# A change to a kernel

A Trainium2 kernel in raw Bass. Each change is traced through the code before it is run; then its result is given, and at the end why.

## The inputs

From the reference program:

~~~python
D_MODEL = 1024
BATCH = 1
SEQ = 512
DEPTH = 1
CHUNK = 64
HEAD_DIM = 64
D_MIX = D_MODEL
LRU_WIDTH = D_MIX // 2
LRU_BLOCKS = LRU_WIDTH // HEAD_DIM
LRU_BLOCK_DIM = LRU_WIDTH // LRU_BLOCKS
CONV_WIDTH = 4
LRU_C = 8.0
SWA_HEADS = D_MIX // 4 // HEAD_DIM
SWA_KV_HEADS = max(SWA_HEADS // 2, 1)
SWA_GROUP = SWA_HEADS // SWA_KV_HEADS
SWA_WIDTH = SWA_HEADS * HEAD_DIM
WINDOW = 128
SWA_NW = WINDOW // CHUNK
SB_HEADS = D_MIX // 4 // HEAD_DIM
SB_WIDTH = SB_HEADS * HEAD_DIM
SB_BLOCK = 128
SPLIT_SIZES = (LRU_WIDTH, LRU_WIDTH, SWA_WIDTH, SWA_KV_HEADS * HEAD_DIM, SWA_KV_HEADS * HEAD_DIM, SB_WIDTH, SB_WIDTH, SB_WIDTH)
PROJ_WIDTH = sum(SPLIT_SIZES)
NUM_BUCKETS = 32
MAX_DISTANCE = 128
N_EXPERTS = 32
TOP_K = 4
D_EXPERT = D_MODEL
SWIGLU_ALPHA = 1.702
SWIGLU_LIMIT = 7.0
MOE_BLOCK = 256
DN_ALPHA = (2 * DEPTH) ** 0.25
DN_BETA = (8 * DEPTH) ** -0.25
LN_EPS = 1e-5
RMS_EPS = 1e-6
kernel_name = 'hybrid_lru_swa_stickbreak_moe_deepnorm'
def setup_inputs(seed: int = 0) -> dict:
    key = jax.random.key(seed)
    k = jax.random.split(key, 32)
    L, D = DEPTH, D_MODEL
    def nrm(i, shape, scale):
        return scale * jax.random.normal(k[i], shape, jnp.float32)
    u = jax.random.uniform(k[31], (L, LRU_WIDTH), jnp.float32, 0.9, 0.999)
    a0 = u ** (1.0 / LRU_C)
    lru_lambda = jnp.log(a0) - jnp.log1p(-a0)
    return {
        'x': nrm(0, (BATCH, SEQ, D), 1.0),
        'ln_in_g': 1.0 + nrm(1, (D,), 0.02),
        'ln_in_b': nrm(2, (D,), 0.02),
        'rel_bias': nrm(3, (NUM_BUCKETS, SWA_HEADS), 0.5),
        'w_in': nrm(4, (L, D, PROJ_WIDTH), D ** -0.5),
        'b_in': nrm(5, (L, PROJ_WIDTH), 0.01),
        'conv_w': nrm(6, (L, CONV_WIDTH, LRU_WIDTH), CONV_WIDTH ** -0.5),
        'conv_b': nrm(7, (L, LRU_WIDTH), 0.01),
        'w_rg_a': nrm(8, (L, LRU_BLOCKS, LRU_BLOCK_DIM, LRU_BLOCK_DIM), LRU_BLOCK_DIM ** -0.5),
        'b_rg_a': nrm(9, (L, LRU_WIDTH), 0.01),
        'w_rg_x': nrm(10, (L, LRU_BLOCKS, LRU_BLOCK_DIM, LRU_BLOCK_DIM), LRU_BLOCK_DIM ** -0.5),
        'b_rg_x': nrm(11, (L, LRU_WIDTH), 0.01),
        'lru_lambda': lru_lambda,
        'sinks': nrm(12, (L, SWA_HEADS), 0.5),
        'grp_gain': 1.0 + nrm(13, (L, D_MIX), 0.02),
        'w_out': nrm(14, (L, D_MIX, D), DN_BETA * D_MIX ** -0.5),
        'b_out': nrm(15, (L, D), 0.01),
        'ln1_g': 1.0 + nrm(16, (L, D), 0.02),
        'ln1_b': nrm(17, (L, D), 0.02),
        'w_router': nrm(18, (L, D, N_EXPERTS), D ** -0.5),
        'b_router': nrm(19, (L, N_EXPERTS), 0.01),
        'w_exp_in': nrm(20, (L, N_EXPERTS, D, 2 * D_EXPERT), D ** -0.5),
        'b_exp_in': nrm(21, (L, N_EXPERTS, 2 * D_EXPERT), 0.01),
        'w_exp_out': nrm(22, (L, N_EXPERTS, D_EXPERT, D), DN_BETA * D_EXPERT ** -0.5),
        'b_exp_out': nrm(23, (L, N_EXPERTS, D), 0.01),
        'ln2_g': 1.0 + nrm(24, (L, D), 0.02),
        'ln2_b': nrm(25, (L, D), 0.02),
    }
def setup_inputs(seed=0):
    import zlib
    import numpy as np
    out = dict(_drawn_inputs(seed))
    spreads = {}
    factors = {'b_rg_a': 24.066,
     'b_rg_x': 8.0,
     'sinks': 7.746,
     'grp_gain': 3.163,
     'b_out': 3.976,
     'b_router': 3.049,
     'b_exp_in': 8.0,
     'b_exp_out': 8.0,
     'ln2_g': 8.094,
     'ln2_b': 7.99}
    for name, (base, spread) in spreads.items():
        noise = np.random.default_rng([zlib.crc32(name.encode()), seed]).standard_normal(out[name].shape)
        drawn = base * np.exp(spread * noise) if base else spread * noise
        out[name] = jnp.asarray(drawn.astype(out[name].dtype))
    for name, factor in factors.items():
        out[name] = (out[name] * factor).astype(out[name].dtype)
    return out
~~~

## The kernel

This version passes the check below. Parts that the changes do not touch are left out, as marked.

~~~python
import math
from contextlib import ExitStack
import concourse.bass as bass
import numpy as np
from concourse import mybir
F32 = mybir.dt.float32
F32R = mybir.dt.float32r
BF16 = mybir.dt.bfloat16
I32 = mybir.dt.int32
ALU = mybir.AluOpType
ACT = mybir.ActivationFunctionType
AX = mybir.AxisListType
P = 128
SEQ = 512
D = 1024
NT = SEQ // P
KD = D // P
LRU_TILES = 4
# ... lines 19 to 26 left out
ALPHA_DN = 2.0 ** 0.25
LN_EPS = 1e-5
# ... lines 29 to 40 left out
RAW = 12
PARTS = 4
CW = 2048
MIX_CHUNKS = 13
IN_CHUNKS = KD
# ... lines 46 to 54 left out
AHEAD = min(PARTS - 1, OUT_CHUNKS)
# ... lines 56 to 62 stand in the diff
C_ONES = C_STRICT + P
# ... lines 64 to 69 left out
C_EPS = C_NEG_DUMP + 1
NCONST = C_EPS + 1
V_BIN = 0
# ... lines 73 to 78 left out
V_SINK = V_GAIN + 8
V_LNG = V_SINK + 2
V_LNB = V_LNG + KD
# ... lines 82 to 115 left out
GROUPS = [(512, (0, 1, 2, 3)), (256, (4, 5)), (256, (6, 7))]
def jobs(*names):
    return [("job", name) for name in names]
# ... lines 119 to 132 stand in the diff
        def sem(name):
            return ctx.enter_context(nc.semaphore(name))
        def sb(name, shape, dt=F32, where=ctx):
            return where.enter_context(nc.sbuf_tensor(name, shape, dt))
        def dram(name, shape, dt=F32):
            return nc.dram_tensor(name, shape, dt, kind="Internal").ap()
        h1_dram = dram("h1_dram", [SEQ, D])
        acc_dram = dram("acc_dram", [SEQ + P, D])
        rel_dram = dram("rel_dram", [4, CHUNK, NREL])
        bias_dram = dram("bias_dram", [E, 4, 3, 512], BF16)
# ... lines 143 to 148 stand in the diff
        gate_parts = sb("gate_parts", [P, NT, 3, E + 1], BF16)
        count = sb("count", [P, E])
        limit = sb("limit", [P, 1])
        gated_limit = sb("gated_limit", [P, 1])
        dst_row = sb("dst_row", [P, BEHIND + 1], I32)
        slot = sb("slot", [P, BEHIND + 1, 2])
        ident = cst[:, C_ID:C_ID + P]
        tri = cst[:, C_TRI:C_TRI + P]
        strict = cst[:, C_STRICT:C_STRICT + P]
        ones = cst[:, C_ONES:C_ONES + P]
        mix = ExitStack()
        def mb(name, shape, dt=F32):
# ... lines 161 to 174 stand in the diff
        band = mb("band", [P, 2, P])
        band0 = mb("band0", [P, 2, P])
        tmp = mb("tmp", [P, SEQ])
        stats = mb("stats", [P, NT, 2, 6])
        mv = mb("mv", [P, NT, 2])
        rstd = mb("rstd", [P, NT])
# ... lines 181 to 207 left out
        best = mb("best", [P, NT])
# ... lines 209 to 215 stand in the diff
            n = int(np.prod(shape))
            part = spare[:, used:used + n]
            used += n
            assert used <= spare.shape[1]
# ... lines 220 to 223 left out
        xc = in_slots(LRU_TILES, SEQ)
        sbk = in_slots(2, SEQ)
        kdup = in_slots(2, CHUNK + SEQ)
        vdup = in_slots(NT, 2, P)
        vshift = in_slots(NT, 2, P)
        zl = in_slots(2, KALL)
# ... lines 230 to 236 stand in the diff
        squares += [sbk[:, c, :] for c in range(2)]
# ... lines 238 to 244 stand in the diff
        first_set = sem("first_set")
        param_in = sem("param_in")
        rel_in, row_in, wide_in = sem("rel_in"), sem("row_in"), sem("wide_in")
        rel_ready, rel_copied, rel_out = sem("rel_ready"), sem("rel_copied"), sem("rel_out")
        band_in = sem("band_in")
        zeroed = sem("zeroed")
# ... lines 251 to 257 stand in the diff
        job_ready, job_copied = sem("job_ready"), sem("job_copied")
# ... lines 259 to 274 left out
        h1T_ready, h1T_copied = sem("h1T_ready"), sem("h1T_copied")
# ... lines 276 to 281 left out
        def wide(v):
            return bass.AP(tensor=v.tensor, offset=v.offset, ap=[[0, P], [1, D]])
        w_in, w_out = t["w_in"], t["w_out"]
        def mixer_chunk(g):
            if g < 9:
                src, c = w_in, WIN_ORDER[g]
            else:
                src, c = w_out, g - 9
            return src[:, 256 * c:256 * c + 256].rearrange("(k p) n -> p k n", p=P)
        def stream(turn, c0):
            return c0 + EXP_CHUNKS * turn
# ... lines 293 to 299 stand in the diff
                for i in range(NT):
                    sp.dma_start(x[:, i, :], t["x"][P * i:P * i + P, :]).then_inc(x_in[i], 16)
# ... lines 302 to 327 stand in the diff
                    sp.dma_start(bias_dram[:, :, m, :], bias_parts[E * m:E * m + E, :].rearrange("e (n c) -> e n c", n=4))\
                      .then_inc(table_out, 16)
# ... lines 330 to 336 stand in the diff
                    sp.wait_ge(acc_scaled, i + 1)
                    sp.dma_start(acc_dram[P * i:P * i + P, :], scaled[i]).then_inc(acc_out, 16)
                sp.dma_start(acc_dram[SEQ:SEQ + P, :], scaled_pad).then_inc(acc_out, 16)
# ... lines 340 to 343 left out
            def _(act):
                act.dma_start(vec[:, :], t["channel_params"]).then_inc(param_in, 16)
                act.dma_start(cst[:, :], t["constants"]).then_inc(cst_in, 16)
                act.wait_ge(first_set, 1)
# ... lines 348 to 359 stand in the diff
                def job(name):
                    n = JOB[name]
                    bank = psum[:, n % 4, :]
                    act.wait_ge(job_ready, n + 1)
                    kind, c = name[:-1], int(name[-1]) if name[-1].isdigit() else 0
                    if kind == "bq":
                        for b in range(2):
                            r = slice(64 * b, 64 * b + 64)
                            last = act.activation(sbq[r, 2 * c + b, :], bank[r, :], ACT.Identity, scale=0.125,
                                                  bias=q8[r, 2 + c:3 + c])
                    elif kind == "bk":
                        last = act.activation(sbk[:, c, :], bank, ACT.Identity,
                                              bias=vec[:, V_BIN + 14 + c:V_BIN + 15 + c])
# ... lines 373 to 377 left out
                    elif kind == "sq":
                        for b in range(2):
                            r = slice(64 * b, 64 * b + 64)
                            last = act.activation(qbd[r, c, :, 64 * b:64 * b + 64],
                                                  bank[r, :].rearrange("p (c q) -> p c q", c=NCH), ACT.Identity,
                                                  scale=0.125, bias=q8[r, c:c + 1])
                    elif name == "sk":
                        for j in range(2):
                            r = slice(64 * j, 64 * j + 64)
# ... lines 387 to 392 stand in the diff
                    elif kind == "x":
                        last = act.activation(conv_in[:, c, 3:3 + SEQ], bank, ACT.Identity,
                                              bias=vec[:, V_BIN + c:V_BIN + c + 1])
                    elif kind == "g":
                        last = act.activation(y[:, c, :], bank, ACT.Gelu_apprx_tanh,
                                              bias=vec[:, V_BIN + 4 + c:V_BIN + 5 + c])
# ... lines 399 to 401 left out
                    elif kind == "q":
                        last = act.activation(rms[c], bank, ACT.Sqrt, scale=1.0 / GROUPS[c][0],
                                              bias=cst[:, C_EPS:C_EPS + 1])
# ... lines 405 to 415 left out
                    last.then_inc(job_copied, 1)
# ... lines 417 to 419 left out
                for what, n in STEPS:
# ... lines 421 to 429 stand in the diff
                        act.wait_ge(rel_copied, 1)
                        act.dma_start(rel_dram, rel_sb[:, None, :].broadcast_to([4, CHUNK, NREL])).then_inc(rel_out, 16)
                    elif what == "z":
# ... lines 433 to 443 left out
                        act.activation(lg, lg, ACT.Ln, bias=1.0).then_inc(z_logs, 1)
# ... lines 445 to 447 left out
                    elif what == "a" and n % 2:
                        act.wait_ge(av_ready, n // 2 + 1)
                        act.activation(y[:, 6 + n // 2, :], psum[:, 7, :], ACT.Copy).then_inc(av_copied, 1)
                    elif what == "lru" and n == 0:
# ... lines 452 to 456 left out
                        for c in range(LRU_TILES):
                            if c == 0:
                                act.drain()
                                act.wait_ge(conv_ready, LRU_TILES)
                                act.wait_ge(job_ready, JOB["r7"] + 1)
                            act.activation(conv_in[:, c, 0:SEQ], t_a[:, c, :], ACT.Tanh, scale=pos_hs[:, c:c + 1],
                                           bias=pos_hs[:, c:c + 1])
                            act.drain()
                            act.activation(t_a[:, c, :], t_a[:, c, :], ACT.Exp, scale=neg_hs[:, c:c + 1],
                                           bias=neg_hs[:, c:c + 1]).then_inc(lru_exp, 1)
                    elif what == "lru" and n == 1:
                        for c in range(LRU_TILES):
                            act.wait_ge(lru_om, c + 1)
                            act.activation(conv_in[:, c, 0:SEQ], conv_in[:, c, 0:SEQ], ACT.Sqrt,
                                           scale=0.25).then_inc(lru_sqrt, 1)
                    elif what == "window":
# ... lines 473 to 476 left out
                        for j in range(2):
                            last = act.activation(esink[:, 8 * j:8 * j + 8], nmx[:, 8 * j:8 * j + 8], ACT.Exp,
                                                  bias=vec[:, V_SINK + j:V_SINK + j + 1])
                        last.then_inc(win_exp, 1)
                        load_biases(0)
                    elif what == "squares":
                        act.drain()
                        for c in GROUPS[n][1]:
                            if n == 0:
                                act.wait_ge(lru_out, c + 1)
                            act.activation(squares[c], y[:, c, :], ACT.Square).then_inc(y_sq, 1)
                act.wait_ge(bsrc_free, 1)
                load_biases(1)
                act.dma_start(gain_b, wide(t["ln1_g"])).then_inc(ln1_in, 16)
                act.dma_start(shift_b, wide(t["ln1_b"])).then_inc(ln1_in, 16)
                for i in range(NT + 1):
                    if i < NT:
# ... lines 494 to 499 stand in the diff
                                       ACT.Copy).then_inc(h1T_copied, 1)
# ... lines 501 to 505 left out
            def _(pool):
# ... lines 507 to 510 left out
                pool.memset(conv_in[:, :, 0:3], 0.0)
# ... lines 512 to 526 stand in the diff
                    pool.tensor_copy(parts, bsrc)
                    for m in range(1, 3):
                        for k in range(m, 3):
                            rows = slice(E * k, E * k + E)
                            pool.drain()
                            pool.tensor_tensor(bsrc[rows, :], bsrc[rows, :], parts[rows, :], ALU.subtract)
                            pool.drain()
                            last = pool.tensor_copy(parts[rows, :], bsrc[rows, :])
                    last.then_inc(bsrc_free, 1)
                    pool.drain()
                for h in range(4):
                    pool.wait_ge(w_exp, h + 1)
                    for b in range(NT):
                        blk = z[:, KOFF[b]:KOFF[b] + P]
# ... lines 541 to 548 stand in the diff
                pool.memset(scaled_pad, 0.0)
                for i in range(NT):
                    pool.wait_ge(h1_ready, i + 1)
                    pool.tensor_scalar(scaled[i], x[:, i, :], ALPHA_DN, None, ALU.mult).then_inc(acc_scaled, 1)
            @block.vector
# ... lines 554 to 563 stand in the diff
                        dve.bn_stats(stats[:, i, n, :], x[:, i, 512 * n:512 * n + 512])
# ... lines 565 to 575 stand in the diff
                dve.tensor_tensor(sp_a[:, :], sp_b[:, :], lam, ALU.max).then_inc(small_ready, 1)
                dve.tensor_scalar(sp_d[:, :], lam, -1.0, 0.0, ALU.mult, ALU.max)
                dve.tensor_scalar(q8[:, 0:2], vec[:, V_BIN + 8:V_BIN + 10], 0.125, None, ALU.mult)
                dve.tensor_scalar(q8[:, 2:4], vec[:, V_BIN + 12:V_BIN + 14], 0.125, None, ALU.mult)
# ... lines 580 to 603 left out
                def group_norm(g):
                    dve.wait_ge(job_copied, JOB[f"q{g}"] + 1)
                    dve.reciprocal(rms[g], rms[g])
                    dve.drain()
                    for c in GROUPS[g][1]:
# ... lines 609 to 614 stand in the diff
                        dve.drain()
# ... lines 616 to 619 left out
                    elif what == "s":
                        dve.wait_ge(sums_ready, n + 1)
                        dve.tensor_tensor(z[:, 0:512], z[:, 0:512], psum[:, 4, :], ALU.subtract)
                        z2 = z[:, 512:KALL].rearrange("p (b s) -> p b s", b=2)
                        dve.tensor_tensor(z2, z2, psum[:, 5:7, 0:384], ALU.subtract).then_inc(sums_used, 1)
                    elif (what, n) == ("job", "sk"):
# ... lines 626 to 633 stand in the diff
                        c = int(n[1])
                        dve.wait_ge(job_copied, JOB[n] + 1)
                        dve.tensor_scalar(xc[:, c, :], conv_in[:, c, 0:SEQ], vec[:, V_CONVW + c:V_CONVW + c + 1],
                                          vec[:, V_CONVB + c:V_CONVB + c + 1], ALU.mult, ALU.add)
# ... lines 638 to 643 left out
                    elif what == "window":
# ... lines 645 to 648 left out
                        dve.wait_ge(job_copied, JOB["w3"] + 1)
# ... lines 650 to 677 left out
                    elif what == "lru" and n == 1:
# ... lines 679 to 682 left out
                        for c in range(LRU_TILES):
                            dve.tensor_tensor_scan(xc[:, c, :], t_a[:, c, :], t_x[:, c, :], 0.0, ALU.mult, ALU.add)
                    elif what == "lru" and n == 2:
                        dve.wait_ge(job_copied, JOB["g3"] + 1)
                        for c in range(LRU_TILES):
# ... lines 688 to 699 stand in the diff
                        dve.tensor_tensor(r, r, psum[:, 2 * (i % 2) + n, :], ALU.add).then_inc(out_added, 1)
# ... lines 701 to 703 left out
                    dve.bn_aggr(mv[:, i, :], stats[:, i, :, :])
                    dve.drain()
                    dve.tensor_scalar(rstd[:, i:i + 1], mv[:, i, 1:2], LN_EPS, None, ALU.add).then_inc(var1_ready, 1)
# ... lines 707 to 713 left out
                    dve.tensor_tensor(x[:, i, :], x[:, i, :], shift_b, ALU.add).then_inc(h1_ready, 1)
# ... lines 715 to 732 left out
                dve.tensor_tensor(left[:, :, :], logit, top[:, :, 0:1].broadcast_to([P, NT, E]),
                                  ALU.subtract).then_inc(top_ready, 1)
# ... lines 735 to 788 left out
            def _(pe):
                pe.wait_ge(cst_in, 16)
                for i in range(NT):
                    pe.wait_ge(xn_ready, i + 1)
                    for k in range(KD):
                        last = pe.transpose(psum[:, k, P * i:P * i + P], x[:, i, P * k:P * k + P], ident)
                        if i == NT - 1:
                            last.then_inc(hT_ready, 1)
                chunk_of = {name: (g, half) for g, names in enumerate(IN_JOBS) for half, name in enumerate(names)}
                def job(name):
                    n = JOB[name]
                    bank = psum[:, n % 4, :]
                    if n >= 4:
# ... lines 802 to 808 stand in the diff
                        return
                    if name[0] == "w":
# ... lines 811 to 815 left out
                        last.then_inc(job_ready, 1)
                        return
                    if name[0] == "q":
                        g = int(name[1])
                        tiles = GROUPS[g][1]
# ... lines 821 to 823 left out
                        last.then_inc(job_ready, 1)
                        return
                    if name[0] == "t":
# ... lines 827 to 829 left out
                        last.then_inc(job_ready, 1)
                        return
                    if name[0] == "v":
                        pe.wait_ge(vshift_ready, 1)
                        pe.wait_ge(job_copied, JOB[f"t{name[1]}"] + 1)
                        for i in range(4):
                            m = 4 * int(name[1]) + i
                            j, c = divmod(m, NCH)
                            v = (vdup[:, c // 2, j, :] if c % 2 else vshift[:, c // 2, j, :])
# ... lines 839 to 861 stand in the diff
                    if h:
# ... lines 863 to 878 left out
                def values(h):
                    pe.wait_ge(w_ready, h + 1)
                    pe.wait_ge(job_copied, JOB["bv1"] + 1)
# ... lines 882 to 888 left out
                for what, n in STEPS:
                    if what == "job":
                        job(n)
                    elif what == "rel":
                        pe.wait_ge(rel_in, 16)
                        pe.wait_ge(hT_copied, KD)
# ... lines 895 to 900 left out
                    elif what == "a":
                        values(n)
                def project(i):
                    if i >= 2:
                        pe.wait_ge(out_added, 2 * (i - 1))
# ... lines 906 to 912 stand in the diff
                            last = pe.matmul(psum[:, 2 * (i % 2) + c // 2, 256 * (c % 2):256 * (c % 2) + 256],
                                             y[:, k, P * i:P * i + P], mixer_raw(g)[:, k, :], start=(k == 0),
                                             stop=(k == KD - 1))
# ... lines 916 to 936 left out
                pe.wait_ge(job_copied, len(JOBS))
# ... lines 938 to 980 left out
        lo = eb("lo", [P, PARTS, CW], F32R)
# ... lines 982 to 1027 left out
        with ex, nc.Block() as block:
            @block.sync
            def _(sp):
                def load(src, turn, c0):
# ... lines 1032 to 1035 left out
                    sp.wait_ge(lo_done, stream(turn, c0) - (RAW - 1))
# ... lines 1037 to 1046 left out
                def bias(v, e):
# ... lines 1048 to 1056 left out
                half = RAW - IN_CHUNKS
# ... lines 1058 to 1086 left out
            def _(act):
                def part(turn, c0):
                    act.wait_ge(raw_in[c0 % RAW], raw_full(turn, c0))
                    if c0 >= PARTS:
                        act.wait_ge(chunk_used, stream(turn, c0) - (PARTS - 1))
                    act.activation(hi[:, c0 % PARTS, :], raw[:, c0 % RAW, :], ACT.Copy).then_inc(hi_done, 1)
                def x_part(v):
                    act.wait_ge(xT_ready, v + 1)
                    act.activation(x_hi[:, :, :], psum[:, 6:8, :].rearrange("p a (b s) -> p (a b) s", s=SLOTS),
                                   ACT.Copy).then_inc(x_hi_done, 1)
                def a_part(v):
                    act.wait_ge(aT_ready, v + 1)
                    act.activation(a_hi[:, :, :], psum[:, 6:8, :].rearrange("p a (b s) -> p (a b) s", s=SLOTS),
                                   ACT.Copy).then_inc(a_hi_done, 1)
# ... lines 1101 to 1105 left out
                def scale_y(v, turn, c0, col):
# ... lines 1107 to 1111 left out
                    act.activation(ye[:, :].rearrange("p (a n) -> p a n", a=2), psum[:, 4:6, :], ACT.Copy,
                                   scale=slot[:, col, 1:2]).then_inc(y_scaled, 1)
                def offer_part(h):
                    for i in range(NT):
                        act.wait_ge(offer_ready, NT * h + i + 1)
                        act.activation(offer[i][:, 512 * h:512 * h + 512], psum[:, 4 + i, :], ACT.Copy).then_inc(offer_copied, 1)
# ... lines 1118 to 1120 left out
                act.activation(gateT[:, :], psum[:, 5, 0:P], ACT.Copy).then_inc(gateT_copied, 1)
# ... lines 1122 to 1161 left out
            def _(pool):
# ... lines 1163 to 1187 left out
                def scatter(v, col):
                    pool.wait_ge(y_scaled, v + 1)
                    if is_first(v):
                        for done in offer_out:
                            pool.wait_ge(done, 16)
# ... lines 1193 to 1361 left out
            def _(pe):
# ... lines 1363 to 1389 left out
                def products(turn, c0, bank, banks, steps, s_hi, s_lo, k0, first, closes=False):
                    pe.wait_ge(hi_done, stream(turn, c0) + 1)
                    pe.wait_ge(lo_done, stream(turn, c0) + 1)
                    w_hi, w_lo = hi[:, c0 % PARTS, :], lo[:, c0 % PARTS, :]
# ... lines 1394 to 1467 left out
        with ExitStack() as fin, nc.Block() as block:
# ... lines 1469 to 1490 left out
            def _(act):
                for i in range(NT + 1):
# ... lines 1493 to 1495 left out
                    if i:
                        act.wait_ge(off_ready, i)
                        act.activation(s[:, i - 1, :], s[:, i - 1, :], ACT.Identity, scale=rstd2[:, i - 1:i],
                                       bias=off2[:, i - 1:i]).then_inc(normed, 1)
# ... lines 1500 to 1572 left out
~~~

## The check

Each version is built for the chip and then run in the instruction-level simulator with its race detector on. The run must end, and the outputs must be finite and agree with the reference within bounds. A version can fail by a data race, a semaphore race, a deadlock, NaN or inf, wrong values, a read of memory that it has not written, or a refusal by the build. The simulator fills memory that was never written with NaN and refuses most reads of bytes that still belong to an earlier tile.

## Change 1, to the kernel above

~~~diff
--- before.py
+++ after.py
@@ -56,7 +56,12 @@
 WIN_ORDER = [0, 1, 6, 7, 8, 4, 5, 2, 3]
 IN_JOBS = [("x0", "x1"), ("x2", "x3"), ("bq0", "bq1"), ("bk0", "bk1"), ("bv0", "bv1"), ("sq0", "sq1"),
            ("sk", "sv"), ("g0", "g1"), ("g2", "g3")]
-MIX_RAW = 4
+MIX_SLOTS = 4
+MIX_RAW = 2
+def mixer_slot(g):
+    return g % MIX_RAW if g < 11 else MIX_RAW + g % MIX_RAW
+def mixer_full(g):
+    return 16 * (g // MIX_RAW + 1) if g < 11 else 16
 C_ID = 0
 C_TRI = C_ID + P
 C_STRICT = C_TRI + P
@@ -119,14 +124,15 @@
 STEPS = (jobs("x0") + [("rel", 0)] + jobs("x1", "x2", "x3", "bq0", "r0", "r1", "r2", "r3", "bq1")
          + jobs("r4", "r5", "r6", "r7", "bk0", "bk1")
          + [("z", 0)] + jobs("bv0") + [("lru", 0)] + jobs("bv1") + [("s", 0)] + jobs("sq0") + [("a", 0)]
-         + [("z", 1)] + jobs("sq1", "sk") + [("lru", 1), ("s", 1)] + jobs("sv") + [("a", 1)]
+         + [("z", 1)] + jobs("sq1", "sk") + [("lru", 1), ("s", 1)] + jobs("sv") + [("a", 1)] + jobs("u0")
          + [("z", 2)] + jobs("g0", "w0", "w1", "w2", "w3") + [("window", 0), ("s", 2)] + jobs("g1", "g2") + [("a", 2)]
          + [("z", 3)] + jobs("g3", "t0", "t1", "t2", "t3") + [("lru", 2), ("squares", 0), ("s", 3)]
-         + jobs("q0", "v0", "v1", "v2", "v3") + [("norm", 0), ("squares", 1)] + jobs("q1") + [("a", 3), ("norm", 1)]
+         + jobs("q0") + [("res", 0)] + jobs("v0", "v1", "v2", "v3") + [("norm", 0), ("squares", 1)] + jobs("q1") + [("a", 3), ("norm", 1)]
          + [("squares", 2)] + jobs("q2") + [("norm", 2)])
 JOBS = [name for what, name in STEPS if what == "job"]
 JOB = {name: n for n, name in enumerate(JOBS)}
 DONE_WITH = [max(JOB[name] for name in names) + 1 for names in IN_JOBS]
+IN_ORDER = [name for names in IN_JOBS for name in names]
 def hybrid_layer(nc, t, out):
     ctx = ExitStack()
     with ctx:
@@ -143,6 +149,9 @@
         psum = ctx.enter_context(nc.psum_tensor("banks", [P, 8, 512], F32))
         cst = sb("cst", [P, NCONST])
         vec = sb("vec", [P, NVEC])
+        with ExitStack() as other:
+            w_lo = sb("w_lo", [P, MIX_RAW, CW], F32R, other)
+            w_hi = sb("w_hi", [P, MIX_RAW, CW], F32R, other)
         raw = sb("raw", [P, RAW, CW])
         rank = sb("rank", [P, NT, E + 1])
         gate = sb("gate", [P, NT, E])
@@ -161,14 +170,21 @@
             return sb(name, shape, dt, mix)
         affine = mb("affine", [P, 2, D])
         gain_b, shift_b = affine[:, 0, :], affine[:, 1, :]
+        with ExitStack() as other:
+            hT_lo = sb("hT_lo", [P, KD, SEQ], F32R, other)
+            hT_hi = sb("hT_hi", [P, KD, SEQ], F32R, other)
         x = mb("x", [P, NT, D])
-        hT = mb("hT", [P, KD, SEQ])
+        h1T = mb("h1T", [P, KD, SEQ])
+        h_raw = x[:, :, :].rearrange("p i (a s) -> p (i a) s", a=2)
+        gain_in, shift_in = (h1T[:, 2 * a:2 * a + 2, :].rearrange("p a s -> p (a s)") for a in range(2))
+        rstd0 = mb("rstd0", [P, NT])
+        shift0 = mb("shift0", [P, NT])
         y = mb("y", [P, KD, SEQ])
         sbq = mb("sbq", [P, 4, SEQ])
         vpad = mb("vpad", [P, NT, 4, P])
         qbd = mb("qbd", [P, 2, NCH, P])
         bout_b = mb("bout_b", [P, D])
-        vrow = mb("vrow", [1, 384])
+        vrow = mb("vrow", [1, 256])
         relb = mb("relb", [BKT, 4])
         bias_parts = mb("bias_parts", [3 * E, 2 * F], BF16)
         rel_sb = mb("rel_sb", [4, NREL])
@@ -209,7 +225,7 @@
         gsum = mb("gsum", [P, NT])
         first = mb("first", [P, 1])
         prob = affine[:, :, :].rearrange("p a (b c) -> p (a b) c", c=P)
-        spare = raw[:, MIX_RAW + 2:RAW, :].rearrange("p s n -> p (s n)")
+        spare = raw[:, MIX_SLOTS + 2:RAW, :].rearrange("p s n -> p (s n)")
         used = 0
         def in_slots(*shape):
             nonlocal used
@@ -230,7 +246,7 @@
         z, lg = zl[:, 0, :], zl[:, 1, :]
         wrg = in_slots(LRU_TILES, 2, P)
         sel0 = tmp[:, :].rearrange("p (i s) -> p i s", i=NT)
-        t_a, t_x = (raw[:, s, :].rearrange("p (c s) -> p c s", c=LRU_TILES) for s in (MIX_RAW, MIX_RAW + 1))
+        t_a, t_x = (raw[:, s, :].rearrange("p (c s) -> p c s", c=LRU_TILES) for s in (MIX_SLOTS, MIX_SLOTS + 1))
         rms = [kdup[:, 0, 0:SEQ], kdup[:, 1, 0:SEQ], tmp[:, :]]
         squares = [conv_in[:, c, 0:SEQ] for c in range(4)]
         squares += [vshift[:, 2 * c:2 * c + 2, :, :].rearrange("p a b c -> p (a b c)") for c in range(2)]
@@ -238,7 +254,6 @@
         scaled = [sbq[:, 2 * i:2 * i + 2, :].rearrange("p a s -> p (a s)") for i in range(2)]
         scaled += [vpad[:, 2 * i:2 * i + 2, :, :].rearrange("p a b c -> p (a b c)") for i in range(2)]
         scaled_pad = qbd[:, 0, :, :].rearrange("p a b -> p (a b)")
-        h1T = hT
         bsrc = qbd[0:3 * E, :, :, :].rearrange("p a b c -> p (a b c)")[:, 0:F]
         x_in = [sem(f"x_in{i}") for i in range(NT)]
         cst_in = sem("cst_in")
@@ -251,7 +266,10 @@
         var_ready, std_ready, xn_ready = sem("var_ready"), sem("std_ready"), sem("xn_ready")
         hT_ready, hT_copied = sem("hT_ready"), sem("hT_copied")
         res_ready = sem("res_ready")
-        mix_in = [sem(f"mix_in{s}") for s in range(MIX_RAW)]
+        mix_in = [sem(f"mix_in{s}") for s in range(MIX_SLOTS)]
+        w_hi_done, w_lo_done = sem("w_hi_done"), sem("w_lo_done")
+        h_off, hT_lo_ready = sem("h_off"), sem("hT_lo_ready")
+        x_back, x_again, off0_ready = [sem(f"x_back{i}") for i in range(NT)], sem("x_again"), sem("off0_ready")
         raw_in = [sem(f"raw_in{s}") for s in range(RAW)]
         small_ready = sem("small_ready")
         sp_exp = sem("sp_exp")
@@ -293,7 +311,13 @@
         def raw_full(turn, c0):
             return 16 * (c0 // RAW + 1) + 16 * (EXP_CHUNKS // RAW) * turn
         def mixer_raw(g):
-            return raw[:, g % MIX_RAW, :].rearrange("p (k n) -> p k n", k=KD)
+            return raw[:, mixer_slot(g), :].rearrange("p (k n) -> p k n", k=KD)
+        def mixer_hi(g):
+            return w_hi[:, g % MIX_RAW, :].rearrange("p (k n) -> p k n", k=KD)
+        def mixer_lo(g):
+            return w_lo[:, g % MIX_RAW, :].rearrange("p (k n) -> p k n", k=KD)
+        def half_of(u):
+            return slice(P * (u % 2), P * (u % 2) + P)
         with mix, nc.Block() as block:
             @block.sync
             def _(sp):
@@ -302,26 +326,27 @@
                 for g in range(MIX_CHUNKS):
                     if g == 1:
                         sp.dma_start(relb[:, :], t["rel_bias"]).then_inc(rel_in, 16)
-                        sp.dma_start(vrow[0:1, 0:128], t["b_in"][0:1, 1408:1536]).then_inc(row_in, 16)
-                        sp.dma_start(vrow[0:1, 128:384], t["b_in"][0:1, 2048:2304]).then_inc(row_in, 16)
+                        sp.dma_start(vrow[0:1, :], t["b_in"][0:1, 2048:2304]).then_inc(row_in, 16)
                         sp.dma_start(wrg[:, :, :, :], t["w_rg"]).then_inc(row_in, 16)
                     if g == MIX_RAW:
-                        sp.dma_start(gain_b, wide(t["ln_in_g"])).then_inc(wide_in, 16)
-                        sp.dma_start(shift_b, wide(t["ln_in_b"])).then_inc(wide_in, 16)
                         sp.dma_start(bout_b[:, :], wide(t["b_out"])).then_inc(wide_in, 16)
                         sp.dma_start(w_rt[:, :, :], t["w_router"].rearrange("(k p) e -> p k e", p=P)).then_inc(rt_in, 16)
                         sp.dma_start(b_rt[:, :], t["b_router"]).then_inc(rt_in, 16)
                     if g >= MIX_RAW:
-                        sp.wait_ge(job_ready, DONE_WITH[g - MIX_RAW])
-                    sp.dma_start(mixer_raw(g), mixer_chunk(g)).then_inc(mix_in[g % MIX_RAW], 16)
+                        sp.wait_ge(job_ready, DONE_WITH[(g if g < 11 else g - 2) - MIX_RAW])
+                    sp.dma_start(mixer_raw(g), mixer_chunk(g)).then_inc(mix_in[mixer_slot(g)], 16)
+                sp.dma_start(gain_in, wide(t["ln_in_g"])).then_inc(wide_in, 16)
+                for i in range(NT):
+                    sp.dma_start(x[:, i, :], t["x"][P * i:P * i + P, :]).then_inc(x_back[i], 16)
+                sp.dma_start(shift_in, wide(t["ln_in_b"])).then_inc(wide_in, 16)
                 def ahead(q):
                     e, c = divmod(q, IN_CHUNKS)
                     sp.dma_start(raw[:, q, :], t["w_exp_in"][e, P * c:P * c + P, :]).then_inc(raw_in[q], 16)
                 sp.wait_ge(lru_out, LRU_TILES)
-                for q in range(MIX_RAW, MIX_RAW + 2):
+                for q in range(MIX_SLOTS, MIX_SLOTS + 2):
                     ahead(q)
                 sp.wait_ge(yn_ready, KD)
-                for q in range(MIX_RAW + 2, RAW):
+                for q in range(MIX_SLOTS + 2, RAW):
                     ahead(q)
                 sp.wait_ge(bsrc_free, 2)
                 for m in range(3):
@@ -330,7 +355,7 @@
                 for i in range(NT):
                     if i == NT - 1:
                         sp.wait_ge(out_ready, 2 * NT)
-                        for q in range(MIX_RAW):
+                        for q in range(MIX_SLOTS):
                             ahead(q)
                     sp.wait_ge(h1_ready, i + 1)
                     sp.dma_start(h1_dram[P * i:P * i + P, :], x[:, i, :]).then_inc(h1_out, 16)
@@ -348,12 +373,21 @@
                 act.activation(first[:, :], first[:, :], ACT.Sqrt)
                 for i in range(NT):
                     act.wait_ge(var_ready, i + 1)
-                    act.activation(rstd[:, i:i + 1], rstd[:, i:i + 1], ACT.Sqrt).then_inc(std_ready, 1)
+                    act.activation(rstd0[:, i:i + 1], rstd0[:, i:i + 1], ACT.Sqrt).then_inc(std_ready, 1)
+                def w_part(u):
+                    g = u // 2
+                    act.wait_ge(mix_in[mixer_slot(g)], mixer_full(g))
+                    if g >= MIX_RAW:
+                        act.wait_ge(job_ready, DONE_WITH[g - MIX_RAW])
+                    act.activation(mixer_hi(g)[:, :, half_of(u)], mixer_raw(g)[:, :, half_of(u)],
+                                   ACT.Copy).then_inc(w_hi_done, 1)
+                w_part(0)
                 act.wait_ge(param_in, 16)
                 for k in range(KD):
                     act.wait_ge(hT_ready, k + 1)
-                    act.activation(hT[:, k, :], psum[:, k, :], ACT.Identity, scale=vec[:, V_LNG + k:V_LNG + k + 1],
+                    act.activation(hT_hi[:, k, :], psum[:, k, :], ACT.Identity, scale=vec[:, V_LNG + k:V_LNG + k + 1],
                                    bias=vec[:, V_LNB + k:V_LNB + k + 1]).then_inc(hT_copied, 1)
+                w_part(1)
                 act.wait_ge(small_ready, 1)
                 act.activation(sp_b[:, :], sp_a[:, :], ACT.Exp, scale=-1.0).then_inc(sp_exp, 1)
                 act.wait_ge(zeroed, 1)
@@ -387,6 +421,8 @@
                             last = act.activation(kdup[r, j, CHUNK:CHUNK + SEQ], bank[r, :], ACT.Identity,
                                                   bias=vec[r, V_BIN + 10:V_BIN + 11])
                     elif name == "sv":
+                        last = act.activation(tmp[:, :], bank, ACT.Identity, bias=vec[:, V_BIN + 11:V_BIN + 12])
+                    elif name == "u0":
                         src = bank.rearrange("p (i j d) -> p i j d", i=NT, j=2)
                         for b in range(2):
                             last = act.activation(vdup[:, :, :, 64 * b:64 * b + 64], src, ACT.Copy)
@@ -421,9 +457,15 @@
                     if what == "job":
                         if n == "bq0":
                             act.wait_ge(small_ready, 2)
-                        if n == "w0":
-                            act.wait_ge(res_ready, 1)
                         job(n)
+                        if n in IN_ORDER and IN_ORDER.index(n) + 2 < len(IN_ORDER):
+                            w_part(IN_ORDER.index(n) + 2)
+                    elif what == "res":
+                        act.wait_ge(off0_ready, 1)
+                        for i in range(NT):
+                            act.wait_ge(x_back[i], 16)
+                            act.activation(x[:, i, :], x[:, i, :], ACT.Identity, scale=rstd0[:, i:i + 1],
+                                           bias=shift0[:, i:i + 1]).then_inc(x_again, 1)
                     elif what == "rel":
                         act.wait_ge(rel_ready, 1)
                         act.activation(rel_sb[:, :], psum[0:4, 4, 0:NREL], ACT.Copy).then_inc(rel_copied, 1)
@@ -494,6 +536,7 @@
                         act.wait_ge(var1_ready, i + 1)
                         act.activation(rstd[:, i:i + 1], rstd[:, i:i + 1], ACT.Sqrt).then_inc(std1_ready, 1)
                     if i:
+                        act.wait_ge(res_ready, NT)
                         act.wait_ge(h1T_ready, i)
                         act.activation(h1T[:, :, P * (i - 1):P * i],
                                        psum[:, 4:6, :].rearrange("p a (k s) -> p (a k) s", k=4),
@@ -512,15 +555,12 @@
                 pool.memset(kdup[:, :, 0:CHUNK], 0.0)
                 pool.drain()
                 pool.memset(vshift[0:64, 0, :, :], 0.0).then_inc(zeroed, 1)
-                pool.wait_ge(wide_in, 16 * 3)
-                pool.wait_ge(hT_ready, KD)
-                pool.wait_ge(xn_ready, NT)
-                for i in range(NT):
-                    pool.tensor_tensor(x[:, i, :], x[:, i, :], gain_b, ALU.mult)
-                pool.drain()
-                for i in range(NT):
-                    last = pool.tensor_tensor(x[:, i, :], x[:, i, :], shift_b, ALU.add)
-                last.then_inc(res_ready, 1)
+                pool.wait_ge(param_in, 16)
+                for k in range(KD):
+                    pool.wait_ge(hT_copied, k + 1)
+                    pool.wait_ge(hT_ready, KD if k >= KD - 2 else k + 1)
+                    pool.tensor_scalar(h_raw[:, k, :], hT_hi[:, k, :].bitcast(F32), vec[:, V_LNB + k:V_LNB + k + 1], None,
+                                       ALU.subtract).then_inc(h_off, 1)
                 def split_biases(h):
                     pool.wait_ge(bsrc_in, 16 * 3 * (h + 1))
                     parts = bias_parts[:, F * h:F * h + F]
@@ -541,8 +581,19 @@
                         last = pool.affine_select(out=blk, in_=blk, compare_op=ALU.is_gt, fill=0.0, base=0,
                                                   pattern=[[1, P]], channel_multiplier=-1)
                     last.then_inc(w_ready, 1)
-                    if h >= 2:
-                        split_biases(h - 2)
+                    if h == 2:
+                        split_biases(0)
+                pool.wait_ge(wide_in, 16 * 3)
+                pool.tensor_scalar(gain_in, gain_in, ALPHA_DN, None, ALU.mult)
+                pool.tensor_scalar(shift_in, shift_in, ALPHA_DN, None, ALU.mult)
+                pool.drain()
+                pool.tensor_tensor(shift_in, shift_in, bout_b[:, :], ALU.add)
+                for i in range(NT):
+                    pool.wait_ge(x_again, i + 1)
+                    pool.tensor_tensor(x[:, i, :], x[:, i, :], gain_in, ALU.mult)
+                    pool.drain()
+                    pool.tensor_tensor(x[:, i, :], x[:, i, :], shift_in, ALU.add).then_inc(res_ready, 1)
+                split_biases(1)
                 pool.drain()
                 pool.memset(rank[:, :, E:E + 1], -1.0)
                 pool.memset(gate_parts[:, :, :, E:E + 1], 0.0)
@@ -554,10 +605,18 @@
             def _(dve):
                 def normalise(i):
                     dve.wait_ge(std_ready, i + 1)
-                    dve.reciprocal(rstd[:, i:i + 1], rstd[:, i:i + 1])
-                    dve.drain()
-                    dve.tensor_scalar(x[:, i, :], x[:, i, :], mv[:, i, 0:1], rstd[:, i:i + 1], ALU.subtract,
+                    dve.reciprocal(rstd0[:, i:i + 1], rstd0[:, i:i + 1])
+                    dve.drain()
+                    dve.tensor_scalar(x[:, i, :], x[:, i, :], mv[:, i, 0:1], rstd0[:, i:i + 1], ALU.subtract,
                                       ALU.mult).then_inc(xn_ready, 1)
+                def w_part(u):
+                    dve.wait_ge(w_hi_done, u + 1)
+                    dve.tensor_tensor(mixer_lo(u // 2)[:, :, half_of(u)], mixer_raw(u // 2)[:, :, half_of(u)],
+                                      mixer_hi(u // 2)[:, :, half_of(u)].bitcast(F32), ALU.subtract).then_inc(w_lo_done, 1)
+                def h_part(k):
+                    dve.wait_ge(h_off, k + 1)
+                    dve.scalar_tensor_tensor(hT_lo[:, k, :], psum[:, k, :], vec[:, V_LNG + k:V_LNG + k + 1], h_raw[:, k, :],
+                                             ALU.mult, ALU.subtract).then_inc(hT_lo_ready, 1)
                 for i in range(NT):
                     dve.wait_ge(x_in[i], 16)
                     for n in range(2):
@@ -565,11 +624,17 @@
                     dve.drain()
                     dve.bn_aggr(mv[:, i, :], stats[:, i, :, :])
                     dve.drain()
-                    dve.tensor_scalar(rstd[:, i:i + 1], mv[:, i, 1:2], LN_EPS, None, ALU.add).then_inc(var_ready, 1)
+                    dve.tensor_scalar(rstd0[:, i:i + 1], mv[:, i, 1:2], LN_EPS, None, ALU.add).then_inc(var_ready, 1)
                     if i:
                         normalise(i - 1)
                 normalise(NT - 1)
+                w_part(0)
                 dve.wait_ge(param_in, 16)
+                for k in range(KD):
+                    h_part(k)
+                w_part(1)
+                dve.scalar_tensor_tensor(shift0[:, :], mv[:, :, 0], -1.0, rstd0[:, :], ALU.mult,
+                                         ALU.mult).then_inc(off0_ready, 1)
                 lam = vec[:, V_LAM:V_LAM + 4]
                 dve.tensor_scalar(sp_b[:, :], lam, -1.0, None, ALU.mult)
                 dve.drain()
@@ -609,6 +674,8 @@
                         dve.scalar_tensor_tensor(y[:, c, :], y[:, c, :], vec[:, V_GAIN + c:V_GAIN + c + 1],
                                                  rms[g], ALU.mult, ALU.mult).then_inc(yn_ready, 1)
                 for what, n in STEPS:
+                    if what == "job" and n in IN_ORDER and IN_ORDER.index(n) + 2 < len(IN_ORDER):
+                        w_part(IN_ORDER.index(n) + 2)
                     if what == "z":
                         dve.wait_ge(z_logs, n + 1)
                         dve.scalar_tensor_tensor(lg, z, 0.0, lg, ALU.max, ALU.add)
@@ -626,8 +693,8 @@
                         dve.wait_ge(job_copied, JOB["sk"] + 1)
                         dve.tensor_copy(kdup[64:128, 0, :], kdup[0:64, 0, :])
                         dve.tensor_copy(kdup[0:64, 1, :], kdup[64:128, 1, :]).then_inc(kdup_ready, 1)
-                    elif (what, n) == ("job", "sv"):
-                        dve.wait_ge(job_copied, JOB["sv"] + 1)
+                    elif (what, n) == ("job", "u0"):
+                        dve.wait_ge(job_copied, JOB["u0"] + 1)
                         dve.tensor_copy(vshift[64:128, :, :, :], vdup[0:64, :, :, :])
                         dve.tensor_copy(vshift[0:64, 1:NT, :, :], vdup[64:128, 0:NT - 1, :, :]).then_inc(vshift_ready, 1)
                     elif what == "job" and n[0] == "x":
@@ -688,12 +755,9 @@
                             dve.tensor_tensor(y[:, c, :], y[:, c, :], xc[:, c, :], ALU.mult).then_inc(lru_out, 1)
                     elif what == "norm":
                         group_norm(n)
-                dve.wait_ge(res_ready, 1)
-                for i in range(NT):
-                    dve.scalar_tensor_tensor(x[:, i, :], x[:, i, :], ALPHA_DN, bout_b[:, :], ALU.mult, ALU.add)
-                dve.drain()
                 dve.wait_ge(ln1_in, 32)
                 for i in range(NT):
+                    dve.wait_ge(res_ready, i + 1)
                     for n in range(2):
                         dve.wait_ge(out_ready, 2 * i + n + 1)
                         r = x[:, i, 512 * n:512 * n + 512]
@@ -802,7 +866,7 @@
                         pe.wait_ge(job_copied, n - 3)
                     if name[0] == "r":
                         c = int(name[1])
-                        pe.wait_ge(row_in, 16 * 3)
+                        pe.wait_ge(row_in, 16 * 2)
                         pe.wait_ge(conv_ready, c // 2 + 1)
                         pe.matmul(bank, wrg[:, c // 2, c % 2, :], xc[:, c // 2, :], start=True,
                                   stop=True).then_inc(job_ready, 1)
@@ -839,23 +903,36 @@
                             last = pe.matmul(bank[:, P * i:P * i + P], v, prob[:, m, :], start=True, stop=True)
                         last.then_inc(job_ready, 1)
                         return
+                    if name == "u0":
+                        pe.wait_ge(job_copied, JOB["sv"] + 1)
+                        for i in range(NT):
+                            last = pe.transpose(bank[:, P * i:P * i + P], tmp[:, P * i:P * i + P], ident)
+                        last.then_inc(job_ready, 1)
+                        return
                     g, half = chunk_of[name]
-                    w = mixer_raw(g)
-                    pe.wait_ge(mix_in[g % MIX_RAW], 16 * (g // MIX_RAW + 1))
-                    if name[:2] in ("bv", "sv"):
-                        tiles, lo, width, row = (range(2 * half, 2 * half + 2), 0, 256, 128) if name[0] == "b" else (
-                            range(NT), 128, 128, 0)
-                        for m, i in enumerate(tiles):
-                            o = bank[:, width * m:width * m + width]
+                    u = 2 * g + half
+                    high, low = mixer_hi(g), mixer_lo(g)
+                    if name[:2] == "bv":
+                        pe.wait_ge(w_lo_done, 2 * g + 2)
+                        for m in range(2):
+                            tile = slice(P * (2 * half + m), P * (2 * half + m) + P)
+                            o = bank[:, 256 * m:256 * m + 256]
+                            for h, w in ((hT_hi, high), (hT_hi, low), (hT_lo, high)):
+                                for k in range(KD):
+                                    pe.matmul(o, h[:, k, tile], w[:, k, :], start=(h is hT_hi and w is high and k == 0), stop=False)
+                            last = pe.matmul(o, ones[0:1, :], vrow[0:1, :], start=False, stop=True)
+                    else:
+                        own = half_of(u)
+                        for w, h, signal, done in ((high, hT_hi, hT_copied, w_hi_done), (low, hT_hi, None, w_lo_done),
+                                                   (high, hT_lo, hT_lo_ready, w_lo_done)):
+                            pe.wait_ge(done, u + 1)
+                            if u == 0 and w is high and h is hT_hi:
+                                pe.wait_ge(hT_lo_ready, 1)
                             for k in range(KD):
-                                pe.matmul(o, hT[:, k, P * i:P * i + P], w[:, k, lo:lo + width], start=(k == 0), stop=False)
-                            last = pe.matmul(o, ones[0:1, :], vrow[0:1, row:row + width], start=False, stop=True)
-                    else:
-                        for k in range(KD):
-                            if name == JOBS[0]:
-                                pe.wait_ge(hT_copied, k + 1)
-                            last = pe.matmul(bank, w[:, k, P * half:P * half + P], hT[:, k, :], start=(k == 0),
-                                             stop=(k == KD - 1))
+                                if u == 0 and signal is not None:
+                                    pe.wait_ge(signal, k + 1)
+                                last = pe.matmul(bank, w[:, k, own], h[:, k, :], start=(k == 0 and w is high and h is hT_hi),
+                                                 stop=(k == KD - 1 and h is hT_lo))
                     last.then_inc(job_ready, 1)
                 def logits(h):
                     pe.wait_ge(job_copied, JOB["bk1"] + 1)
@@ -906,7 +983,7 @@
                     for c in range(4):
                         g = 9 + c
                         if i == 0:
-                            pe.wait_ge(mix_in[g % MIX_RAW], 16 * (g // MIX_RAW + 1))
+                            pe.wait_ge(mix_in[mixer_slot(g)], mixer_full(g))
                         for k in range(KD):
                             if i == 0 and c == 0:
                                 pe.wait_ge(yn_ready, k + 1)
~~~

### Trace

**1. Hunks, in order.**
- Constants: `MIX_SLOTS = 4`, `MIX_RAW = 2`, `mixer_slot`, `mixer_full`.
- `STEPS`: new job `u0` and step `res`; new list `IN_ORDER`.
- `w_lo`, `w_hi` are allocated in a stack that closes before `raw`; `hT_lo`, `hT_hi` in one that closes before `x` and `h1T`.
- `gain_in`, `shift_in` are views of `h1T`, `h_raw` a view of `x`; `rstd0` and `shift0` are new; `vrow` shrinks.
- New semaphores: `w_hi_done`, `w_lo_done`, `h_off`, `hT_lo_ready`, `x_back`, `x_again`, `off0_ready`.
- sync: chunk waits change; gain, x and shift are loaded after the chunks.
- scalar: `w_part`, `hT_hi`, `sv` into `tmp`, `u0`, `res`, a `res_ready` wait before `h1T`.
- gpsimd: `h_raw`; the residual affine moves after the head loop.
- vector: `w_part`, `h_part`, `shift0`, `u0`; the residual scaling is removed.
- tensor: three-product projections, `u0`, `row_in` at 32.

**2. What aliases what?** A context exit frees the tensor, so the next allocation starts at its address. `w_lo` and `w_hi` are 2·2048·4 = 16 KiB each. With upward allocation `w_lo` is raw slots 0 and 1, and `w_hi` is slots 2 and 3. `hT_lo` (16 KiB) is `x`; `hT_hi` is `h1T`. The indices fit this: `mixer_slot` gives 0 and 1 for g < 11, 3 for g = 11 and 2 for g = 12. Growth is two 16-byte tensors against 512 bytes less `vrow`. The allocator body is not printed.

**3. Is a slot overwritten too early?** Sync waits `DONE_WITH[(g if g < 11 else g - 2) - MIX_RAW]`.
- g=2 into slot 0 waits for x1, the last user of chunk 0.
- g=8 into slot 0 waits `DONE_WITH[6]`, sk and sv of chunk 6.
- g=9 into slot 1 waits for chunk 7, and g=10 into slot 0 for chunk 8.
- g=11 into slot 3 is `w_hi` slot 1, last held by chunk 7; its index is 7. g=12 into slot 2 is `w_hi` slot 0, last held by chunk 8; its index is 8.

Counts: chunk 10 is the sixth load of slot 0, and `mixer_full(10)` = 96; chunks 11 and 12 expect 16, each the first load of its semaphore. All agree.

**4. Is `w_part` ordered?** Scalar waits `mix_in`, then for g ≥ 2 `DONE_WITH[g - MIX_RAW]`, so `w_hi` is free. Vector waits `w_hi_done >= u+1` and subtracts in place over the raw half; scalar's other half has disjoint columns. The tensor engine waits `u+1` on both. `bv0` reads all 256 columns and waits `w_lo_done >= 2*4+2 = 10`; part 9 is issued at step bk1, earlier.

**5. Can that scheme deadlock?** Parts 0 and 1 come before the steps; part idx+2 follows job idx. Part 4 follows x2 and needs x1. Part 8 follows bk0 and needs bq1. Part 12 follows sq0 and needs bv1. Part 14 follows sk and needs sq1. Part 16 follows g0 and needs sv. In each case the needed job stands earlier in `STEPS`. Vector's part idx+2 waits for scalar's step idx, which needs tensor job idx, whose parts date from earlier steps. No cycle among the printed lines.

**6. Does gpsimd overwrite `x` under the transposes?** `h_raw[:, k, :]` is `x[:, k//2, 512*(k%2):...]`. `hT_ready` counts only the i = 3 transposes, and the Trainium skill says matmuls start and complete in program order. At count 1 every i < 3 transpose is over, so k = 0 to 5 (tiles 0 to 2) are free. k = 6 and 7 lie in tile 3, still being read by later k; the code waits for `KD` there. That question is answered by `KD if k >= KD - 2`.

**7. PSUM banks at the start.** Vector reads bank k in `h_part` after `h_off`, which follows `hT_copied`, so scalar has left bank k. The tensor engine is at most in later banks. Job x0 writes bank 0: it waits `hT_lo_ready >= 1` and `hT_copied >= 1` first. x1 and `rel` (bank 4) follow x0, whose third pass waits `hT_lo_ready` up to 8. No collision pair remains there. `h_part` has one PSUM and one SBUF tensor input, within the Trainium skill's limit of one PSUM tensor.

**8. Values.** lo = psum·g − (hi − b) = (psum·g + b) − hi. The three products high·hi, low·hi and high·lo omit only low·low. `start` is true once, and `stop` falls on the last; for `bv` the bias row ends the group. The second 256-column group of the bank starts after the first is complete, so clearing bits costs nothing.

**9. `sv` and `u0`.** Chunk 6 is columns 1280 to 1535; half 1 starts at 1408 = 11·128, hence `V_BIN + 11`. `sv` leaves channels by tokens in `tmp`; four transposes restore tokens by (j, d) at 128·i, matching `"p (i j d)"`. The tensor engine waits for `job_copied` of sv. `vrow` is 256 wide, and `row_in` receives two increments, 32. `tmp` was `sel0` and `rms[2]`; q2 writes it far later. Other uses of `tmp`, if any, are in left-out lines. Bank rotation moves by one from `u0`, but all printed readers use `n % 4`, and `project` is protected by `len(JOBS)` if its calls follow that line; they are not printed.

**10. Reloading `x`.** Sync passes g = 12 only after g3, the last `hT` reader in `STEPS`, so `gain_in`, `x` and `shift_in` land on dead `hT` data. Gpsimd's and vector's earlier accesses are before x0 through `hT_lo_ready`. `wide_in` totals 48, and gpsimd waits for all of it.

**11. The residual.** `shift0` = −mean·rstd0, computed after the last reciprocal and drain; `off0_ready` covers it. Scalar rebuilds the normalised `x`; gpsimd multiplies by α·g and adds α·b + bout, with drains between each write and its read (the shift sum precedes the loop's drain). Vector waits `res_ready >= i+1`. `rstd0` is separate from the later `rstd`.

**12. Does `h1T` hit `gain_in`?** Scalar's write of `h1T` waits `res_ready >= NT`, after gpsimd's last read. Gpsimd reaches that point after head 3's masks and needs `x_again`, issued inside scalar's steps, before scalar's later waits. `split_biases(0)` still precedes scalar's `bsrc_free >= 1`; `split_biases(1)` follows the second load, which scalar issues without needing the residual. No circle.

**13. Removed waits.** Scalar's `res_ready` before w0 protected `affine`, which no early load now fills, since gain and shift went to `h1T`. Any left-out wait on `res_ready` cannot be checked.

**14. Weighing.** No printed line yields a fault. The riskiest new access is gpsimd's write of `h_raw` over tile 3 of `x` during the transposes, closed by `pool.wait_ge(hT_ready, KD if k >= KD - 2 else k + 1)`; next is reuse of `w_hi` slots by chunks 11 and 12, closed by `g - 2`. Residual doubt lies in the freed-stack aliasing and hidden uses of `tmp`. The forecast is a pass.

Verdict before the run: it passes the check (chance of passing: 81 in 100).

### Result

The version passed the check. It also gave the right result on a Trainium2 chip.

## Why change 1 passed

A near version failed with a data race:

~~~text
RaceCondition: Single-core race (core 0)
WRITE(h1T) without proper synchronization with prior op READ(h1T) which is Pool instruction #53, but this WRITE is only synchronized with Pool instructions through #50.
Prior Instruction I-558 :  PL TensorTensor wait:S[x_again]>=4 out=[dt.float32@x_set+3072:[[4096, 128], [1, 1024]]] in=[dt.float32@x_set+3072:[[4096, 128], [1, 1024]], dt.float32@h1T_set:[[4096, 128], [1, 1024]]] op=AluOpType.mult 
Current Instruction I-455 : ACT Activation wait:S[h1T_ready]>=1 out=[dt.float32@h1T_set:[[4096, 128], [512, 8], [1, 128]]] in=[dt.float32@banks_set+2048:[[4096, 128], [1, 1024]], 0, 1, 0] func=ActivationFunctionType.Copy  update:S[h1T_copied]++1
~~~

From that version to this one:

~~~diff
--- before.py
+++ after.py
@@ -537,4 +537,5 @@
                         act.activation(rstd[:, i:i + 1], rstd[:, i:i + 1], ACT.Sqrt).then_inc(std1_ready, 1)
                     if i:
+                        act.wait_ge(res_ready, NT)
                         act.wait_ge(h1T_ready, i)
                         act.activation(h1T[:, :, P * (i - 1):P * i],
~~~

The easiest place to break is the reuse of `h1T`. Its first two column blocks are `gain_in` and the next two `shift_in`, which gpsimd reads for every `x` tile, while scalar later writes transposed columns over all eight blocks.

The line that keeps them apart is `act.wait_ge(res_ready, NT)`, the only line by which the near version differs. `res_ready` reaches `NT` = 4 with gpsimd's last `ALU.add` on tile 3, after its last read of both views.

Without it, the message names the pair. Pool I-558 is the multiply whose output starts at `x_set+3072`, tile 3, reading 1024 elements of `h1T_set`. Scalar I-455 is the first `h1T` copy, with `wait:S[h1T_ready]>=1`. Scalar had also waited `var1_ready` at 2, and vector raises that after `res_ready` 2, so the order reached likely only tile 1's add, consistent with "through #50"; tile 3's multiply is #53.

In the kernel before the change, `gain_b` was a view of `affine`, and `h1T` was `hT`, so this copy did not overwrite a gain.

The added wait cannot block for ever: gpsimd needs `x_again`, which scalar issues in its steps, and `split_biases(1)` follows the counted adds. The rule, from the code and the message, is that one tile's readiness does not order a write against reads of a buffer shared by all tiles.

The trace in hindsight. The forecast was right. Step 12 decided it: it asks "Does `h1T` hit `gain_in`?" and closes it with `res_ready >= NT`, the very line the near version lacks. Step 14 ranked the write of `h_raw` and the `w_hi` slots as riskier, though the near run shows the `h1T` write is a true edge.

Step 2 rested on an allocator that is not printed, step 9 on left-out uses of `tmp` and the calls of `project`, and step 13 on left-out waits. The passing run and the right result on the chip settle that aliasing and those uses for this version.

To carry over. When per-tile work reads a shared buffer that another engine will later overwrite, check that the first overwrite waits for the last tile's read, not only for the tile it belongs to.
